# A change to a kernel

A Trainium2 kernel in Tile. Each change is traced through the code before it is run; then its result is given, and at the end why.

## The reference

~~~python
import numpy as np
def setup_inputs():
    batch, length, dim = (32, 4096, 256)
    window_size = 64
    stride = 32
    return {'x': np.random.randn(batch, length, dim).astype(np.float32), 'window_size': window_size, 'stride': stride}
def reference(x: np.ndarray, window_size: int, stride: int) -> np.ndarray:
    batch, length, dim = x.shape
    n_windows = (length - window_size) // stride + 1
    result = np.zeros((batch, n_windows, window_size, dim), dtype=np.float32)
    for i in range(n_windows):
        start = i * stride
        result[:, i] = x[:, start:start + window_size].copy()
    return result
import numpy as _np_drawn
_drawn = setup_inputs
def setup_inputs():
    _np_drawn.random.seed(210685406)
    return _drawn()
~~~

## The kernel

This version passes the check below.

~~~python
from contextlib import ExitStack
import concourse.bass as bass
import concourse.tile as tile
from concourse import mybir
from concourse._compat import with_exitstack
DIRECT, IN, OUT = 32768, 16384, 16384
class Copier:
    def __init__(self, nc, tc, x, out, B, L, D, W, S, n_win):
        assert W == 2 * S and L % S == 0
        self.nc, self.tc, self.x, self.out = nc, tc, x, out
        self.B = B
        self.blk = S * D
        self.nb = L // S
        self.nw = n_win
        self.total = 0
        self.done = tc.alloc_semaphore("done")
    def xap(self, block, dims):
        return bass.AP(self.x.tensor, self.x.offset + block * self.blk, dims)
    def oap(self, elem, dims):
        return bass.AP(self.out.tensor, self.out.offset + elem, dims)
    def count(self, dma):
        dma.then_inc(self.done, 16)
        self.total += 16
    def windows(self, q, b, w0, n, half=None, piece=DIRECT, count=None):
        blk = self.blk
        size = 2 * blk if half is None else blk
        off = blk if half else 0
        (count or self.count)(
            q.dma_start(
                out=self.oap((b * self.nw + w0) * 2 * blk + off, [[2 * blk, n], [1, size]]),
                in_=bass.AP(
                    self.x.tensor,
                    self.x.offset + (b * self.nb + w0) * blk + off,
                    [[blk, n], [1, size]],
                ),
                max_dma_last_dim=piece,
            )
        )
    def load(self, q, t, b):
        return q.dma_start(
            out=t[:, :], in_=self.xap(b * self.nb, [[self.blk, self.nb], [1, self.blk]]),
            max_dma_last_dim=IN,
        )
    def store(self, q, t, b, half, p0=0, n=None):
        blk = self.blk
        n = self.nb if n is None else n
        w = b * self.nw + p0 - half
        return q.dma_start(
            out=self.oap(w * 2 * blk + half * blk, [[2 * blk, n], [1, blk]]),
            in_=t[p0 : p0 + n, :],
            max_dma_last_dim=OUT,
        )
class Staging:
    def __init__(self, c, pool, dtype, batches, bufs):
        self.c, self.batches = c, batches
        self.tiles = [pool.tile([128, c.blk], dtype, name=f"xb{i}") for i in range(bufs)]
        self.loaded = [c.tc.alloc_semaphore(f"loaded{i}") for i in range(bufs)]
        self.stored = [c.tc.alloc_semaphore(f"stored{i}") for i in range(bufs)]
    def load(self, q, g):
        n, i = divmod(g, len(self.tiles))
        if n:
            q.wait_ge(self.stored[i], 32 * n)
        self.c.load(q, self.tiles[i], self.batches[g]).then_inc(self.loaded[i], 16)
    def store(self, q, g):
        n, i = divmod(g, len(self.tiles))
        q.wait_ge(self.loaded[i], 16 * (n + 1))
        if g == len(self.batches) - 1:
            for half, p0, rows in ((0, 0, 112), (0, 112, 15), (1, 1, 15), (1, 16, 112)):
                self.c.count(self.c.store(q, self.tiles[i], self.batches[g], half, p0, rows))
            return
        for half in (0, 1):
            self.c.store(q, self.tiles[i], self.batches[g], half).then_inc(self.stored[i], 16)
    def wait_stored(self, q, g):
        n, i = divmod(g, len(self.tiles))
        q.wait_ge(self.stored[i], 32 * (n + 1))
    def run(self, q):
        bufs = len(self.tiles)
        for first in range(0, len(self.batches), bufs):
            group = range(first, min(first + bufs, len(self.batches)))
            for g in group:
                self.load(q, g)
            for g in group:
                self.store(q, g)
@with_exitstack
def kernel_body(
    ctx: ExitStack,
    tc: tile.TileContext,
    x: bass.AP,
    window_size: bass.AP,
    stride: bass.AP,
    out: bass.AP,
):
    nc = tc.nc
    W, S = int(window_size), int(stride)
    B, L, D = x.shape
    n_win = (L - W) // S + 1
    assert out.shape == (B, n_win, W, D)
    c = Copier(nc, tc, x, out, B, L, D, W, S, n_win)
    staged = [*range(1, B - 3, 3), B - 2, 0]
    direct = [b for b in range(B) if b not in staged]
    pool = ctx.enter_context(tc.tile_pool(name="xb", bufs=1))
    st = Staging(c, pool, x.dtype, staged, 6)
    ring_d, ring_s = nc.sync, nc.scalar
    spilled = staged[:-1]
    waits = {b: [g for g, n in enumerate(spilled) if abs(n - b) == 1] for b in direct}
    per, loads, stores = 6, 6 * 17, 34
    def first(b):
        return 0 if b - 1 not in spilled else 8 if len(waits[b]) == 2 else 15
    def rest_parts(b):
        if len(waits[b]) == 2:
            return [(0, 8), (120, 7)]
        return [(0 if b - 1 in spilled else 112, 15)]
    def stored_turn(b):
        return max(
            [(g // per) * (loads + per * stores) + loads + (g % per + 1) * stores for g in waits[b]],
            default=0,
        )
    with tc.tile_critical():
        st.run(ring_s)
        turns = share = 0
        rests = []
        def rest(slack):
            nonlocal turns
            for b in list(rests):
                if turns >= stored_turn(b) + slack:
                    rests.remove(b)
                    for g in waits[b]:
                        st.wait_stored(ring_d, g)
                    for w, n in rest_parts(b):
                        c.windows(ring_d, b, w, n)
                        turns += 3
        for b in direct:
            for j in range(7):
                at = turns % (loads + per * stores)
                share += 12 if at < loads else 9
                if share >= 12:
                    share -= 12
                    turns += 4
                    c.windows(ring_d, b, first(b) + 16 * j, 16, 0)
                    c.windows(ring_d, b, first(b) + 16 * j, 16, 1)
                else:
                    turns += 3
                    c.windows(ring_d, b, first(b) + 16 * j, 16)
            rests.append(b)
            rest(34)
        rest(-10000)
        ring_d.wait_ge(c.done, c.total)
_INS = ['x', 'window_size', 'stride']
_OUTS = [((32, 127, 64, 256), 'float32')]
_NUMBERS = {'window_size': 64, 'stride': 32}
def kernel(**inputs):
    import numpy as _np
    import concourse.bacc as _bacc
    import concourse.tile as _tile
    from concourse import mybir as _mybir
    from concourse.bass_utils import run_bass_kernel_spmd as _run
    nc = _bacc.Bacc("TRN2", target_bir_lowering=False, num_devices=1)
    arrays, args = {}, []
    for name in _INS:
        if name in _NUMBERS:
            args.append(_NUMBERS[name])
            continue
        a = _np.ascontiguousarray(inputs[name])
        if a.dtype.kind in "iu":
            a = a.astype(_np.int64)
        arrays[f"in_{name}_dram"] = a
        args.append(nc.dram_tensor(f"in_{name}_dram", a.shape, _mybir.dt.from_np(a.dtype), kind="ExternalInput").ap())
    for i, (shape, dtype) in enumerate(_OUTS):
        dt = _mybir.dt.from_np(_np.dtype(dtype))
        args.append(nc.dram_tensor(f"out_{i}_dram", shape, dt, kind="ExternalOutput").ap())
    with _tile.TileContext(nc) as tc:
        kernel_body(tc, *args)
    r = _run(nc, [arrays], core_ids=[0])
    got = tuple(r.results[0][f"out_{i}_dram"] for i in range(len(_OUTS)))
    return got[0]
~~~

## The check

Each version is built for the chip and then run in the instruction-level simulator with its race detector on. The run must end, and the outputs must be finite and agree with the reference within bounds. A version can fail by a data race, a semaphore race, a deadlock, NaN or inf, wrong values, a read of memory that it has not written, or a refusal by the build. The simulator fills memory that was never written with NaN and refuses most reads of bytes that still belong to an earlier tile. Tile gives a tile its slot at its first write; tiles of one tag take their slots in the order in which the code first writes them, while other ready work may be reordered; a deadlock over slots is found when the kernel is built.

## Change 1, to the kernel above

~~~diff
--- before.py
+++ after.py
@@ -4,6 +4,7 @@
 from concourse import mybir
 from concourse._compat import with_exitstack
 DIRECT, IN, OUT = 32768, 16384, 16384
+PIECES = (32768,)
 class Copier:
     def __init__(self, nc, tc, x, out, B, L, D, W, S, n_win):
         assert W == 2 * S and L % S == 0
@@ -14,6 +15,8 @@
         self.nw = n_win
         self.total = 0
         self.done = tc.alloc_semaphore("done")
+        self.last = tc.alloc_semaphore("last")
+        self.last_total = 0
     def xap(self, block, dims):
         return bass.AP(self.x.tensor, self.x.offset + block * self.blk, dims)
     def oap(self, elem, dims):
@@ -21,6 +24,9 @@
     def count(self, dma):
         dma.then_inc(self.done, 16)
         self.total += 16
+    def count_last(self, dma):
+        dma.then_inc(self.last, 16)
+        self.last_total += 16
     def windows(self, q, b, w0, n, half=None, piece=DIRECT, count=None):
         blk = self.blk
         size = 2 * blk if half is None else blk
@@ -66,7 +72,7 @@
         q.wait_ge(self.loaded[i], 16 * (n + 1))
         if g == len(self.batches) - 1:
             for half, p0, rows in ((0, 0, 112), (0, 112, 15), (1, 1, 15), (1, 16, 112)):
-                self.c.count(self.c.store(q, self.tiles[i], self.batches[g], half, p0, rows))
+                self.c.count_last(self.c.store(q, self.tiles[i], self.batches[g], half, p0, rows))
             return
         for half in (0, 1):
             self.c.store(q, self.tiles[i], self.batches[g], half).then_inc(self.stored[i], 16)
@@ -96,7 +102,7 @@
     n_win = (L - W) // S + 1
     assert out.shape == (B, n_win, W, D)
     c = Copier(nc, tc, x, out, B, L, D, W, S, n_win)
-    staged = [*range(1, B - 3, 3), B - 2, 0]
+    staged = [*range(1, B - 3, 3), B - 2]
     direct = [b for b in range(B) if b not in staged]
     pool = ctx.enter_context(tc.tile_pool(name="xb", bufs=1))
     st = Staging(c, pool, x.dtype, staged, 6)
@@ -110,29 +116,20 @@
         if len(waits[b]) == 2:
             return [(0, 8), (120, 7)]
         return [(0 if b - 1 in spilled else 112, 15)]
-    def stored_turn(b):
-        return max(
-            [(g // per) * (loads + per * stores) + loads + (g % per + 1) * stores for g in waits[b]],
-            default=0,
-        )
+    soft = tc.alloc_semaphore("soft")
+    soft_total = 0
+    def count_soft(dma):
+        nonlocal soft_total
+        dma.then_inc(soft, 16)
+        soft_total += 16
     with tc.tile_critical():
         st.run(ring_s)
         turns = share = 0
         rests = []
-        def rest(slack):
-            nonlocal turns
-            for b in list(rests):
-                if turns >= stored_turn(b) + slack:
-                    rests.remove(b)
-                    for g in waits[b]:
-                        st.wait_stored(ring_d, g)
-                    for w, n in rest_parts(b):
-                        c.windows(ring_d, b, w, n)
-                        turns += 3
         for b in direct:
             for j in range(7):
                 at = turns % (loads + per * stores)
-                share += 12 if at < loads else 9
+                share += 9 if at < loads else 2
                 if share >= 12:
                     share -= 12
                     turns += 4
@@ -142,9 +139,16 @@
                     turns += 3
                     c.windows(ring_d, b, first(b) + 16 * j, 16)
             rests.append(b)
-            rest(34)
-        rest(-10000)
+        ring_r = nc.gpsimd
+        ring_r.wait_ge(c.done, c.total - 16 * 3)
+        for i, b in enumerate(sorted(rests, key=lambda b: max(waits[b], default=0))):
+            for g in waits[b]:
+                st.wait_stored(ring_r, g)
+            for w, n in rest_parts(b):
+                c.windows(ring_r, b, w, n, None, PIECES[i % 1], count_soft)
         ring_d.wait_ge(c.done, c.total)
+        ring_d.wait_ge(soft, soft_total)
+        ring_d.wait_ge(c.last, c.last_total)
 _INS = ['x', 'window_size', 'stride']
 _OUTS = [((32, 127, 64, 256), 'float32')]
 _NUMBERS = {'window_size': 64, 'stride': 32}
~~~

### Trace

1. Hunks in order.
 - `PIECES` is a one-element tuple.
 - `Copier` gains the semaphore `last` and `last_total`.
 - `count_last` increments `last`.
 - The final staged batch's four stores move from `done` to `last`.
 - `staged` loses its trailing 0.
 - `stored_turn` goes, and `soft` with `count_soft` arrives.
 - The inner `rest` and its slack calls go, and the share weights change from 12/9 to 9/2.
 - The rests move after the loop onto `nc.gpsimd`, behind `ring_r.wait_ge(c.done, c.total - 16 * 3)`.
 - Two final waits are added, on `soft` and `last`.

2. The staged list. `range(1, 29, 3)` gives 1, 4, 7, ..., 28, ten values, then 30, so there are 11 batches with g = 0..10. `spilled = staged[:-1]` now drops 30 instead of 0. `direct` has 21 batches: 0, 2, 3, 5, 6, ..., 26, 27, 29, 31.

3. Does any store leave `out`? A normal store with half 0 writes 128 windows from b*127, so its last row lands in window 0 of batch b+1. With half 1 it starts at b*127 - 1, in window 126 of batch b-1. For b = 1 that is element window 126, inside batch 0. For b = 28, half 0 reaches 29's window 0. Batch 30 is g = 10 and takes the four-piece branch: half 0 rows 0..111 and 112..126; half 1 rows 1..15 into windows 0..14 and rows 16..127 into windows 15..126. It spills nowhere, and every access is in bounds.

4. Does every spilled window get rewritten after the spill?
 - Batch 0: `waits` = [0], `first` = 0 because -1 is not spilled. The loop writes windows 0..111, and the rest is (112, 15), which covers 126.
 - Batch 2: `waits` = [0], `first` = 15. The loop writes 15..126, and the rest is (0, 15).
 - Batch 3: `waits` = [1], `first` = 0, rest (112, 15).
 - Batch 27: `waits` = [9], rest (112, 15).
 - Batch 29: only 28 is spilled, so `waits` = [9], `first` = 15, rest (0, 15). Batch 30 leaves its window 126 alone.
 - Batch 31: `waits` is empty, `first` = 0, rest (112, 15).
 
 All 127 windows are covered in each case, and loop writes never touch the spilled window. The two-wait cases 8 and (120, 7) are now unreachable.

5. Is each rest ordered after the spill it overwrites? `st.wait_stored(ring_r, g)` waits for `stored[i]` at 32*(n+1). For g = 0 (slot 0) that is 32, and for g = 6 (slot 0) it is 64. The stores of g = 6 cannot add to `stored[0]` before `load` has waited for 32, so 32 can only mean both halves of g = 0. For g = 9, slot 3 needs 64: 32 from g = 3 and 32 from g = 9. The full count means the data has landed, as the Trainium skill's DMA page states. Output write-after-write is closed by that line.

6. The staging slots. There are six tiles, one group g = 0..5 and then g = 6..10. `load` for g = 10 waits for `stored[4]` >= 32, supplied by g = 4. `store` waits for `loaded[4]` >= 32. No count is missing: g = 10 never feeds `stored[4]`, and since 10 is not in `spilled`, no rest waits on it.

7. Could the queues block each other? The scalar queue waits only on loads and stores it issued itself. The sync queue's window copies have no waits until the end. The gpsimd queue waits on `done` from sync and `stored` from scalar. Sync then waits on `soft`. That graph has no cycle, and all totals are formed after their DMAs are issued in Python, so a hang is not found.

8. The new gpsimd operands. Each is a DRAM to DRAM copy of 15 rows of 16384 fp32, the same dtype on both sides, with no PSUM. `PIECES[i % 1]` is always 32768, equal to `DIRECT`. The skill allows plain DMAs from that engine. 21 such DMAs of 15 rows make few descriptors. Nothing in the printed lines makes the build refuse.

9. The share loop. From share 0 and at = 0: share 9, one full copy, turns 3; share 18, minus 12 is 6, a split, turns 7; share 15, minus 12 is 3, a split. In the store phase the increment of 2 makes most copies whole. Either branch writes both halves of the same 16 windows, so only the number of `done` increments varies. N is at least 147.

10. What can meet `ring_r.wait_ge(c.done, c.total - 16 * 3)`? All N increments of `done` come from sync window DMAs, with nothing between them. After change 1 neither scalar nor gpsimd adds to `done`. The threshold is 16*(N-3), and at that moment all N DMAs may be in flight. Is the set of increments that meets it fixed? The skill says completion is not FIFO per issuing engine, and that two in-flight DMAs sharing a semaphore can fill each other's count; on HWDGE it also says unused engines' share is posted at once. So any mixture of completions adding up to 16*(N-3) passes the wait, and the last three DMAs' increments are unordered with it. No line of the code closes this.

11. Does that wait guard any data? The rests write windows disjoint from the loop's windows (step 4) and read only `x`, so an early pass corrupts nothing. It only paces. Values would therefore be right, and a data race does not follow. The fault is in the semaphore alone: a threshold that different increments can meet. A detector that takes one queue's increments as ordered would accept it, and having `done` fed by one queue leaves that possibility open.

12. The final waits. `done`, `soft` and `last` are each awaited at their full totals on sync: 16*N, 21*16 = 336, and 4*16 = 64. No increment remains beyond those totals, so these three are unambiguous. The stores counted on `stored` are covered too. For g = 0..9 each spilled store is awaited by some rest, whose `soft` increment is then awaited by sync.

13. Weighing. Coverage, spills, slots, bounds and liveness all close. The one open place is the partial wait on `done` with N unordered DMAs in flight, which matches a wait that different increments can meet. It holds on every schedule, since the threshold lies below the sum of increments already issued without ordering. The forecast is a semaphore race. The remaining doubt is whether the detector treats sync's increments as in order; if it does, the version passes with right values.

Verdict before the run: it fails with a semaphore race (chance of passing: 40 in 100).

### Result

The version failed with a semaphore race.

~~~text
SemaphoreRace: Pool (I-321) waits for semaphore $100 done >= 3200, which can be met by SP (I-117) (incremented it to 16), SP (I-118) (incremented it to 32), SP (I-119) (incremented it to 48), SP (I-120) (incremented it to 64), SP (I-121) (incremented it to 80), SP (I-122) (incremented it to 96), SP (I-123) (incremented it to 112), SP (I-124) (incremented it to 128), SP (I-125) (incremented it to 144), SP (I-126) (incremented it to 160), SP (I-127) (incremented it to 176), SP (I-128) (incremented it to 192), SP (I-129) (incremented it to 208), SP (I-130) (incremented it to 224), SP (I-131) (incremented it to 240), SP (I-132) (incremented it to 256), SP (I-133) (incremented it to 272), SP (I-134) (incremented it to 288), SP (I-135) (incremented it to 304), SP (I-136) (incremented it to 320), SP (I-137) (incremented it to 336), SP (I-138) (incremented it to 352), SP (I-139) (incremented it 
~~~

## Trying a fix

Step 10 found it. In the message, Pool (I-321) waits for `done` >= 3200, which is 16*(203-3), while SP made 203 unordered increments; its list is cut. The repair counts the last three chunks elsewhere, so Pool can await all of `done` and keep its early start.

~~~diff
--- before.py
+++ after.py
@@ -130,16 +130,17 @@
             for j in range(7):
                 at = turns % (loads + per * stores)
+                tail = c.count_last if b == direct[-1] and j > 3 else None
                 share += 9 if at < loads else 2
                 if share >= 12:
                     share -= 12
                     turns += 4
-                    c.windows(ring_d, b, first(b) + 16 * j, 16, 0)
-                    c.windows(ring_d, b, first(b) + 16 * j, 16, 1)
+                    c.windows(ring_d, b, first(b) + 16 * j, 16, 0, count=tail)
+                    c.windows(ring_d, b, first(b) + 16 * j, 16, 1, count=tail)
                 else:
                     turns += 3
-                    c.windows(ring_d, b, first(b) + 16 * j, 16)
+                    c.windows(ring_d, b, first(b) + 16 * j, 16, count=tail)
             rests.append(b)
         ring_r = nc.gpsimd
-        ring_r.wait_ge(c.done, c.total - 16 * 3)
+        ring_r.wait_ge(c.done, c.total)
         for i, b in enumerate(sorted(rests, key=lambda b: max(waits[b], default=0))):
             for g in waits[b]:
~~~

Both waits on `done` now need every increment of it, so no choice is left. The last three chunks of batch 31 go to `last`, which sync awaits at `last_total`, formed after them. That semaphore now takes increments from the scalar and sync queues, as `done` did in the passing kernel. The windows stay disjoint, and no wait forms a cycle. A second fault hidden behind the first, in the gpsimd waits on `stored`, is the small remaining risk. Chance of passing: 90 in 100.

The patched version passed the check.

The run confirms that the semaphore race is gone and that no other fault shows; the patched version was not run on a chip. The patch cures the fault: the wait on `done` now has its full total. It gives up the free choice of which three increments stay open, and leaves out three chunks, each one or two copies. Awaiting `c.total` with every copy still counted on `done` would also do, without that overlap.

## Why change 1 failed

Among equal DMA increments, such as those on `done` here, one that a wait leaves out is safe only when it is ordered after the wait or after the increments that the wait counted. The Trainium skill's page on DMA gives the ground: completion is not FIFO per issuing engine. Before the change, `done` was awaited only at its full total, which needs every increment. Only the checker objects here: an early pass merely starts the rests sooner.

The trace in hindsight. The forecast was right, and step 10 decided it: the threshold 16*(N-3) over unordered copies. Step 11 rightly kept data harm apart from the semaphore fault. The doubt in step 13, whether the detector takes one queue's increments as in order, is settled: SP's own copies are named as rivals. The patched version's pass agrees with steps 4, 5 and 12, which found the rest of the change closed.

To carry over. When a change adds a wait below the full total of a semaphore fed by several DMAs, check whether the increments left out are ordered after the wait, or after those it counts; issue order among DMAs of one queue, with no wait between them, gives neither.
